# A change to a kernel

A Trainium2 kernel in raw Bass. Each change is traced through the code before it is run; then its result is given, and at the end why.

## The inputs

From the reference program:

~~~python
D_MODEL = 1024
BATCH = 1
SEQ = 256
DEPTH = 2
D_MIX = D_MODEL
D_CONV = D_MIX // 4
D_POOL = D_MIX // 4
D_ATTN = D_MIX // 2
N_HEADS = 4
HEAD_DIM = D_ATTN // (2 * N_HEADS)
V_DIM = 2 * HEAD_DIM
CONV_WIDTH = 31
POOL_WINDOWS = (2, 4, 8, 16)
N_POOL_GROUPS = len(POOL_WINDOWS)
POOL_GROUP_DIM = D_POOL // N_POOL_GROUPS
D_FF = 256 * ((8 * D_MODEL // 3 + 255) // 256)
D_IN = 2 * D_CONV + D_POOL + 3 * D_ATTN
Q_BLOCK = 128
NORM_EPS = 1e-6
GRID_W = 64
CTX_LEN = 256
N_EVEN = (DEPTH + 1) // 2
N_ODD = DEPTH // 2
EPS = 1e-6
FOURIER_GROUPS = 4
FOURIER_GROUP_DIM = 128
FOURIER_WIDTH = FOURIER_GROUPS * FOURIER_GROUP_DIM
CONV_GROUPS = 4
CONV_WIDTH_2 = 512
CONV_K = 3
EVEN_IN = FOURIER_WIDTH + 3 * CONV_WIDTH_2
EVEN_OUT = FOURIER_WIDTH + CONV_WIDTH_2
N_HEADS_2 = 16
N_KV_HEADS = 4
GQA_GROUP = N_HEADS_2 // N_KV_HEADS
HEAD_DIM_2 = 64
Q_DIM = N_HEADS_2 * HEAD_DIM_2
KV_DIM = N_KV_HEADS * HEAD_DIM_2
QKV_OUT = Q_DIM + 2 * KV_DIM
WINDOW = 128
ATT_BLOCK = 128
def setup_inputs(seed=0):
    out = dict(first_inputs(seed))
    for name, value in second_inputs(seed + 1).items():
        if name != "x":
            out[name + "_2"] = value
    return out
def setup_inputs(seed=0):
    import zlib
    import numpy as np
    out = dict(_drawn_inputs(seed))
    spreads = {}
    factors = {'ffn1_norm': 2.698,
     'conv_dw_bias': 2.738,
     'conv_ln_gain': 4.008,
     'conv_ln_bias': 4.471,
     'q_norm': 3.2,
     'k_norm': 3.308,
     'attn_subln': 3.243,
     'ffn2_norm': 3.976,
     'ctx_2': 2.675,
     'b_mod_2': 2.793,
     'norm_mix_g_2': 4.798,
     'norm_ffn_g_2': 12.941,
     'q_norm_g_2': 45.084,
     'k_norm_g_2': 51.369,
     'sink_logit_2': 8.0,
     'b_router_g_2': 34.945,
     'b_router_e_2': 50.732}
    for name, (base, spread) in spreads.items():
        noise = np.random.default_rng([zlib.crc32(name.encode()), seed]).standard_normal(out[name].shape)
        drawn = base * np.exp(spread * noise) if base else spread * noise
        out[name] = __import__('jax').numpy.asarray(drawn.astype(out[name].dtype))
    for name, factor in factors.items():
        out[name] = (out[name] * factor).astype(out[name].dtype)
    return out
~~~

## The kernel

This version passes the check below. Parts that the changes do not touch are left out, as marked.

~~~python
from contextlib import ExitStack
import concourse.bass as bass
import numpy as np
from concourse import mybir
ALU = mybir.AluOpType
ACT = mybir.ActivationFunctionType
X = mybir.AxisListType.X
F32 = mybir.dt.float32
F32R = mybir.dt.float32r
U32 = mybir.dt.uint32
I32 = mybir.dt.int32
P = 128
D = 1024
KD = D // P
SEQ = 256
DEPTH = 2
# ... lines 17 to 20 left out
BANK = 512
# ... lines 22 to 35 left out
EXPERTS = 32
# ... lines 37 to 40 left out
TILES = (4, 2)
BLK = 64
EXTRA = (16, 8)
BLOCKS = tuple(EXPERTS + e for e in EXTRA)
# ... lines 45 to 56 left out
def const_table():
    cols, at = [], {}
    def put(name, a):
        a = np.asarray(a, np.float32).reshape(P, -1)
        at[name] = (sum(c.shape[1] for c in cols), a.shape[1])
        cols.append(a)
    i = np.arange(P)
# ... lines 64 to 70 stand in the diff
    t = np.arange(SEQ)
    freq = (np.float32(10000.0) ** (-np.arange(16, dtype=np.float32) / np.float32(16))).astype(np.float32)
    pos = np.stack([t // 64, t % 64], -1).astype(np.float32)
    ang = (pos[:, :, None] * freq).astype(np.float32).astype(np.float64)
    for name, f in (("cos", np.cos), ("sin", np.sin)):
        put(name, f(ang).reshape(2, P, 32).transpose(1, 0, 2))
# ... lines 77 to 79 left out
    put("dft_l", np.concatenate([np.cos(w) * s, np.sin(w) * s], 1).reshape(2, P, 2 * SEQ).transpose(1, 0, 2))
    dist = np.abs(t[:, None] - t[None, :])
    put("window", np.where(dist <= 128, 0.0, -BIG).reshape(2, P, SEQ).transpose(1, 0, 2))
    put("ndist", (-dist).reshape(2, P, SEQ).transpose(1, 0, 2))
# ... lines 84 to 88 left out
    put("band", band.reshape(4, 2, P, SEQ).transpose(2, 1, 0, 3))
    return np.ascontiguousarray(np.concatenate(cols, 1)), at
def build(nc, A, out):
    G0 = panel_plan()
    _, CA = const_table()
    lam_init = [0.8 - 0.6 * float(np.exp(-0.3 * l)) for l in range(DEPTH)]
# ... lines 95 to 101 stand in the diff
            return ctx.enter_context(nc.sbuf_tensor(name, shape, dt))
        def sem(name):
            return ctx.enter_context(nc.semaphore(name))
        raw = sb("raw", [P, RAW, KD * PC])
        w_hi = sb("w_hi", [P, SPLIT, KD * PC], F32R)
        w_lo = sb("w_lo", [P, SPLIT, KD * PC], F32R)
        t_hi = sb("t_hi", [P, T_COLS], F32R)
        t_lo = sb("t_lo", [P, T_COLS], F32R)
        xres = sb("x_rows", [P, 4, D])
        W = sb("work", [P, R3 + 6144])
        K = sb("consts", [P, CA["resident"][1]])
        ones = sb("ones", [P, P])
        ones_c = sb("ones_over_256", [P, P])
        early = sb("mod_sums_then_router_w", [P, MOD_Q])
        router_w = early[:, 0:DEPTH * KD * NLOG].rearrange("p (l k n) -> p l k n", l=DEPTH, k=KD)
        router_b = sb("router_b", [P, DEPTH, NLOG])
        rows2 = sb("rows2", [P, 2 * HD + HEADS2])
        conv2_w = sb("conv2_w", [P, 4, 3])
        extra_used = sb("extra_blocks", [1, 8], I32)
        eps = sb("eps", [P, 1])
        ss = sb("sum_squares", [P, 64])
        std = sb("std", [P, 64])
# ... lines 124 to 133 stand in the diff
        def k(name):
            a, n = CA[name]
            return K[:, a:a + n]
        def w(a, n):
# ... lines 138 to 140 left out
        def gain(n):
            return w(R3 + 1024 if n < 7 else R1 + 1024 if n == 7 else R1 + 2048, D)
# ... lines 143 to 167 left out
        cols1 = sb("cols1", [P, DEPTH, 2 * CONV_W + 8])
        lam = sb("lam", [P, 8])
        m1 = sb("row_stats", [P, 2, 8])
# ... lines 171 to 200 left out
        ysb = w(R1 + 1024, 1024).rearrange("p (b n) -> p b n", b=2)
        yg = [w(a, 2048).rearrange("p (c n) -> p c n", c=2) for a in (R0, R0 + 2048, R1, R2)]
# ... lines 203 to 231 left out
        r_sl = r(2544, 2, 4)
# ... lines 233 to 238 left out
        r_blk = r(2816, 8, 48)
        r_onehot = r(256, 8, BLK)
# ... lines 241 to 245 left out
        expert_done = sem("expert_panel_done")
# ... lines 247 to 338 left out
        xg_landed = [[sem(f"gathered_{m}_{i}") for i in range(2)] for m in range(DEPTH)]
# ... lines 340 to 345 left out
        y_copied = sem("expert_out_copied")
        y_stored = [sem(f"expert_out_stored_{i}") for i in range(2)]
        ex_landed = [sem(f"extra_raw_landed_{m}") for m in range(DEPTH)]
        ex_gathered = [sem(f"extra_gathered_{m}") for m in range(DEPTH)]
# ... lines 350 to 355 left out
        ex_act = [sem(f"extra_activated_{m}") for m in range(DEPTH)]
        ex_done = [sem(f"extra_block_done_{m}") for m in range(DEPTH)]
        ex_y = [sem(f"extra_out_copied_{m}") for m in range(DEPTH)]
# ... lines 359 to 365 stand in the diff
        TILE0 = [sum(NORMS[:n]) for n in range(13)]
        BANK0 = [2 * t for t in TILE0]
        gain_src = []
        for l in range(DEPTH):
            gain_src += [A["ffn1_norm"][l], A["mix_norm"][l], A["ffn2_norm"][l], A["post_norm"][l]]
        for l in range(DEPTH):
            gain_src += [A["norm_mix_g_2"][l], A["norm_ffn_g_2"][l]]
# ... lines 373 to 378 left out
        MAIN = 6 * EXPERTS
# ... lines 380 to 399 left out
        def _(sp):
            def load(p, j, src, down=False):
                if j in (G0["odd"], G0["odd"] + 1, G0["odd"] + 2, G0["odd"] + 3):
                    sp.wait_ge(expert_done, MAIN - 6 + j - G0["odd"] + 1)
                elif j >= RAW:
                    sp.wait_ge(w_ready, p - RAW + 1)
                dst, landed_in, _ = raw_slot(j)
                sp.dma_start(dst.rearrange("p (k n) -> p k n", k=2 if down else KD), src).then_inc(landed_in, 16)
            def cols(wt, c0):
                return wt.rearrange("(k p) n -> p k n", p=P)[:, :, bass.ds(c0, PC)]
            def rows(wt, k0):
                return wt.rearrange("(k p) n -> p k n", p=P)[:, bass.ds(k0, 2), :]
            sp.dma_start(xres[:, 0:2, :], A["x"][0].rearrange("(t p) d -> p t d", p=P)).then_inc(x_landed, 16)
            def mod_load(f, kk):
                l, c0 = divmod(f * MOD_COLS, 6 * D)
                sp.wait_ge(mod_free, KD * f + kk + 1)
                sp.dma_start(mod_raw, A["w_mod_2"][l][bass.ds(kk * P, P), c0:c0 + MOD_COLS]).then_inc(mod_landed, 16)
            def ffn(f, wg, wu, wd):
# ... lines 418 to 425 left out
                if f % 2:
                    sp.wait_ge(x_ready, 2 * f)
                with sp.Fori(0, 2) as i:
# ... lines 429 to 437 left out
            for l in range(DEPTH):
                ffn(2 * l, A["ffn1_w_gate"][l], A["ffn1_w_up"][l], A["ffn1_w_down"][l])
                panels(f"in{l}", A["w_in"][l], range(0, 9 * PC, PC))
                panels(f"out{l}", A["w_out"][l], range(0, 4 * PC, PC))
                ffn(2 * l + 1, A["ffn2_w_gate"][l], A["ffn2_w_up"][l], A["ffn2_w_down"][l])
            def moe(m):
                w1, w3 = (A[n][m].rearrange("e (p k) n -> p e (k n)", k=KD) for n in ("w1_2", "w3_2"))
                w2 = A["w2_2"][m].rearrange("e (p c) n -> p e (c n)", c=4)
                def part(wt, e, h):
                    return wt[:, bass.ds(e, 1), h * 2048:(h + 1) * 2048]
                def expert_load(y, x, src):
                    sp.wait_ge(expert_done, MAIN * m + y - RAW_UP + 1)
                    sp.dma_start(expert_raw(m, x).rearrange("p (a n) -> p a n", a=1), src).then_inc(expert_landed[x], 16)
                def first_load(x, src):
                    if x < RAW:
                        sp.wait_ge(w_ready, SPLIT_PANELS[m] + x - RAW + 1)
                    else:
                        sp.wait_ge(row_ready, TILE0[10 + 2 * m])
                    sp.dma_start(expert_raw(m, x).rearrange("p (a n) -> p a n", a=1), src).then_inc(expert_landed[x], 16)
# ... lines 457 to 469 left out
                with sp.Fori(2, EXPERTS) as e:
# ... lines 471 to 473 left out
                def extra_loads(e):
                    for j in range(4):
                        sp.dma_start(expert_raw(m, j).rearrange("p (a n) -> p a n", a=1),
                                     part((w1, w3)[j % 2], e, j // 2)).then_inc(ex_landed[m], 16)
                    for h in range(2):
                        sp.dma_start(expert_raw(m, 4 + h).rearrange("p (a n) -> p a n", a=1),
                                     part(w2, e, h)).then_inc(ex_landed[m], 16)
                sp.wait_ge(table_ready, m + 1)
                used = sp.value_load(extra_used[0:1, 0:1], min_val=0, max_val=EXTRA[m])
                with sp.If(used > 0):
                    sp.wait_ge(expert_done, MAIN * (m + 1))
                    extra_loads(sp.value_load(extra_id[0:1, 0:1], min_val=0, max_val=EXPERTS - 1))
                    with sp.Fori(1, EXTRA[m]) as i:
                        e = sp.value_load(extra_id[0:1, bass.ds(i, 1)], min_val=0, max_val=EXPERTS - 1)
                        sp.wait_ge(ex_done[m], i)
                        extra_loads(e)
                    sp.wait_ge(ex_done[m], EXTRA[m])
                    sp.drain()
                with sp.Else():
                    sp.drain()
            panels("even", A["w_in_even_2"][0], range(0, 8 * PC, PC))
            panels("even_out", A["w_out_even_2"][0], range(0, 4 * PC, PC))
            moe(0)
            panels("odd", A["w_qkv_2"][0], range(0, 6 * PC, PC))
            panels("odd_out", A["w_o_2"][0], range(0, 4 * PC, PC))
            moe(1)
        @block.tensor
        def _(pe):
            def product(dst, a, b, start, stop):
                pe.matmul(dst, a[0], b[0], start=start, stop=False)
                pe.matmul(dst, a[0], b[1], start=False, stop=False)
                return pe.matmul(dst, a[1], b[0], start=False, stop=stop)
# ... lines 506 to 523 left out
            def mod_product(f, u, kk, bank):
                pe.wait_ge(act_ready, FF_UNITS * f + u)
                pe.wait_ge(mod_landed, 16 * (KD * f + kk) + 16)
                for a, n in ((0, BANK), (BANK, MOD_Q - BANK)):
                    for q in range(4):
                        mm = pe.matmul(ps[32 * q:32 * q + 32, bank + a // BANK, 0:n], cond[:, kk, :],
                                       mod_raw[:, q * MOD_Q + a:q * MOD_Q + a + n], start=True, stop=True)
                mm.then_inc(mod_free, 1)
            def ffn(f, n):
# ... lines 533 to 535 left out
                def gate_up(u, j, par, mk=None):
                    for half in range(2):
                        if half and mk is not None:
                            mod_product(f, u, mk, 6 - 2 * par)
                        p = p0 + (3 * u - 1 if j else 0) + half
                        pe.wait_ge(w_ready, p + 1)
                        wt = hi3(slot(p0 + j + half))
                        for c in range(2):
                            for kk in range(KD):
                                mm = product(ps[:, 4 + 2 * par + c, half * PC:(half + 1) * PC],
# ... lines 546 to 548 left out
                def ffn_down(u, p, j, par, start=False, stop=False):
# ... lines 550 to 552 left out
                    for c in range(2):
                        for t in range(2):
                            for half in range(2):
                                mm = product(ps[:, 2 * t + half, :], T(AT + (2 * par + c) * 256 + t * P, P),
                                             at(wt, slice(None), c, slice(half * BANK, (half + 1) * BANK)),
# ... lines 558 to 571 left out
            def mix1(l):
# ... lines 573 to 587 left out
                for half in range(2):
                    rows_product(p + 3 + half, hT, 2, lambda t: ps[:, 3 + t, half * 256:half * 256 + 256])
                for half in range(2):
                    rows_product(p + 5 + half, hT, 2, lambda t: ps[:, 5 + t, half * 256:half * 256 + 256])
# ... lines 592 to 608 left out
                for half in range(2):
                    rows_product(p + 7 + half, hT, 2, lambda t: ps[:, (7, 0)[t], half * 256:half * 256 + 256])
# ... lines 611 to 615 left out
                for i, src in enumerate((qn, kn)):
                    pe.wait_ge(qkn_ready, 2 * l + i + 1)
                    for t in range(2):
                        for h in range(4):
                            mm = pe.transpose(ps[:, 3 + 2 * i + t, h * P:(h + 1) * P],
                                              src[:, t * 512 + h * P:t * 512 + (h + 1) * P], ident)
# ... lines 622 to 692 left out
            def even():
# ... lines 694 to 696 left out
                for half in range(2):
                    rows_product(p + half, hT4, 4, lambda t: ps[:, t, half * 256:half * 256 + 256])
                def chans(pp, b0):
                    pe.wait_ge(w_ready, pp + 1)
                    for c in range(2):
                        for kk in range(KD):
                            mm = product(ps[:, b0 + c, :], at(hi3(slot(pp)), slice(None), kk, slice(c * P, (c + 1) * P)),
# ... lines 704 to 740 left out
            def moe(m):
                nt, n = TILES[m], 9 + 2 * m
                nb, b0 = BLOCKS[m], EXPERTS * m
# ... lines 744 to 757 left out
                    for u in range(min(t + 1, nt)):
                        mm = pe.matmul(ps[:, 1, t * 32:(t + 1) * 32], tri if u == t else ones[:, :], r_mem[:, u, :],
                                       start=u == 0, stop=u == min(t, nt - 1))
# ... lines 761 to 767 stand in the diff
                    rows = xg[0:BLK, par, :].rearrange("s (p k) -> s k p", k=KD)
                    for kk in range(KD):
                        mm = pe.transpose(ps[:, par, kk * BLK:(kk + 1) * BLK], rows[:, kk, :], ident[0:BLK, 0:BLK])
                    return mm
                def up_half(par, h, w1, w3):
                    for j in range(4):
                        kk = 4 * h + j
                        first = pe.matmul(ps[0:BLK, 2 + par, :], xT[:, par, kk * BLK:(kk + 1) * BLK],
                                          w1[:, j * BANK:(j + 1) * BANK], start=kk == 0, stop=kk == KD - 1)
                        mm = pe.matmul(ps[BLK:P, 2 + par, :], xT[:, par, kk * BLK:(kk + 1) * BLK],
                                       w3[:, j * BANK:(j + 1) * BANK], start=kk == 0, stop=kk == KD - 1)
                    return first, mm
# ... lines 780 to 784 left out
                def down_half(par, h, w2):
                    for j in range(2):
                        c = 2 * h + j
                        for half in range(2):
                            mm = pe.matmul(ps[BLK * half:BLK * half + BLK, 6 + par, :], am[:, par, c * BLK:(c + 1) * BLK],
                                           w2[:, j * D + half * BANK:j * D + (half + 1) * BANK], start=c == 0, stop=c == 3)
                    return mm
                def turn_rows(b, par):
                    if isinstance(b, int):
                        pe.wait_ge(xg_landed[m][par], 8 * (b - par) + 16)
# ... lines 795 to 797 left out
                def up_of(b, par, y):
                    pe.wait_ge(xT_ready, b0 + b + 1)
                    for h in range(2):
                        if h and not isinstance(b, int):
                            pe.wait_ge(xg_landed[m][1 - par], 8 * (b + par) + 16)
# ... lines 803 to 806 left out
                        first, mm = up_half(par, h, expert_raw(m, x1), expert_raw(m, x3))
                        first.then_inc(expert_done, 1)
                        mm.then_inc(expert_done, 1)
                def down_of(b, par, y, fresh=False):
                    pe.wait_ge(mact_ready, b0 + b + 1)
                    if not fresh:
                        pe.wait_ge(y_copied, b0 + b - 1)
                    for h in range(2):
                        x = down_slot(y, h)
                        pe.wait_ge(expert_landed[x], count(EXPERTS - 1 if y == EXPERTS - 1 else b + 1))
                        down_half(par, h, expert_raw(m, x)).then_inc(expert_done, 1)
                def turn_up(b, par):
                    pe.wait_ge(gu_ready, b0 + b + 1)
                    turn_gu(par).then_inc(gt_ready, 1)
                def block_of(b, par, last=False, fresh=False):
                    up_of(b, par, None)
                    if not last:
                        turn_rows(b + 1, 1 - par)
                    down_of(b - 1, 1 - par, None, fresh)
                    turn_up(b, par)
# ... lines 827 to 830 left out
                block_of(1, 1, fresh=m == 0)
                block_of(2, 0, fresh=m == 0)
                block_of(3, 1)
                with pe.Fori(2, EXPERTS // 2 - 1) as i:
                    for v in range(2):
                        block_of(2 * i + v, v)
                block_of(EXPERTS - 2, 0)
                block_of(EXPERTS - 1, 1, last=True)
                down_of(EXPERTS - 1, 1, EXPERTS - 1)
                used = pe.value_load(extra_used[0:1, 0:1], min_val=0, max_val=EXTRA[m])
                with pe.If(used > 0):
                    pe.wait_ge(y_copied, b0 + EXPERTS)
                    with pe.Fori(0, EXTRA[m]) as i:
                        pe.wait_ge(ex_gathered[m], 16 * i + 16)
                        rows = xg[0:BLK, 0, :].rearrange("s (p k) -> s k p", k=KD)
                        for kk in range(KD):
                            mm = pe.matmul(ps[:, 0, kk * BLK:(kk + 1) * BLK], rows[:, kk, :], ident[0:BLK, 0:BLK],
# ... lines 848 to 860 left out
                        pe.wait_ge(ex_y[m], i + 1)
# ... lines 862 to 926 left out
        def _(act):
            def load(dst, src, s):
                act.dma_start(dst, src).then_inc(s, 16)
            def consts(name):
                a, n = CA[name]
                return A["consts"][:, a:a + n]
            def split(p, j=None, i12=0):
                j = p if j is None else j
                src, landed_in, count = raw_slot(j)
# ... lines 936 to 938 left out
                act.copy(slot(j)[0], src).then_inc(w_hi_ready, 1)
# ... lines 940 to 942 left out
            load(cond[:, :, 0:2], A["cond_cols"], cond_landed)
            load(w(R3 + 2048, 512), consts("ndist"), const_landed)
            load(xres[:, 2:4, :].rearrange("p a b -> p (a b)"), consts("band"), const_landed)
            load(w(R3 + 2560, 1024), A["rows1"].partition_broadcast(P), const_landed)
            act.wait_ge(ones_ready, 1)
            for half in range(2):
                load(pool_bd[64 * half:64 * half + 64, :, :, 64 * half:64 * half + 64].rearrange("p l c n -> p (l c) n"),
                     A["pool_w"].rearrange("l (c h) i o -> h i (l c) o", h=2)[half], const_landed)
            load(cols1[:, :, :], A["cols1"], const_landed)
            load(router_b[:, :, :].rearrange("p l n -> p (l n)"), A["router_b"].partition_broadcast(P), const_landed)
            load(rows2[:, :], A["rows2"].partition_broadcast(P), const_landed)
            load(conv2_w[:, :, :], A["conv2_cols"], const_landed)
# ... lines 955 to 958 left out
            def norm(n, mid=None):
# ... lines 960 to 965 left out
                for t in range(nt // 2, nt):
                    act.activation(hrow[:, t, :], xres[:, t, :], ACT.Square, scale=D ** -0.5, accum_out=ss[:, t:t + 1])
# ... lines 968 to 974 left out
                for j in range(2 * NORMS[n]):
                    act.wait_ge(tr_ready, BANK0[n] + j + 1)
                    act.copy(t_hi[:, j * BANK:(j + 1) * BANK], ps[:, j, :]).then_inc(hT_hi, 1)
                if n < 7:
                    load(gain(n + 1), gain_src[n + 1].partition_broadcast(P), gain_landed)
            def ffn(f):
# ... lines 981 to 990 left out
                with act.Fori(0, 2) as i:
# ... lines 992 to 997 left out
            def mix1(l):
# ... lines 999 to 1011 left out
                act.activation(sqt, psf[:, 3 * BANK:5 * BANK], ACT.Square).then_inc(sq_ready, 1)
# ... lines 1013 to 1017 left out
                act.activation(sqt, psf[:, 5 * BANK:7 * BANK], ACT.Square).then_inc(sq_ready, 1)
# ... lines 1019 to 1087 left out
            def load_taps(l):
                for c in range(2):
                    load(tapw[c].rearrange("p q j m -> p (q j m)"), A["tap_blocks"][l, c], taps_landed)
            load_taps(0)
            def spread_rows(l, v, dst, streams, landed_in):
                for s in streams:
                    a = (6 * l + v) * D
                    load(dst[:, s, :], mod_dram[s, a:a + D].partition_broadcast(P), landed_in)
            def norm_rows(n):
                l, v = divmod(n - 8, 2)
                streams = (0, 1)[:NORMS[n] // 2]
                load(gain(n), gain_src[n].partition_broadcast(P), modb_landed)
                spread_rows(l, 3 * v + 1, sc_rows, streams, modb_landed)
# ... lines 1101 to 1108 stand in the diff
                norm(4 * l + 2, mid=G0[f"ffn{2 * l + 1}"] + 1)
                if l == 1:
                    act.wait_ge(mod_stored, 64 * 2)
                    load(xres[:, 2:4, :], A["ctx_2"][0].rearrange("(t p) d -> p t d", p=P), x_landed)
# ... lines 1113 to 1150 left out
            def moe(m):
                nt, n = TILES[m], 9 + 2 * m
                b0 = EXPERTS * m
                streams = (0, 1)[:nt // 2]
                act.wait_ge(router_landed, 16)
                for h, half in enumerate((t_hi, t_lo)):
                    a = act.copy(half[:, T_ROUTER:T_ROUTER + 8 * NLOG].rearrange("p (k s n) -> p k s n", k=4, s=2)[:, :, 0, :],
# ... lines 1158 to 1168 left out
                def rows_T(b, par):
                    act.wait_ge(xgt_ready, b0 + b + 1)
                    act.copy(xT[:, par, :], ps[:, par, :]).then_inc(xT_ready, 1)
                def up_copy(b, par):
                    act.wait_ge(expert_done, MAIN * m + (6 * b + 2 if not isinstance(b, int) or b else 4))
                    act.copy(gusb[:, par, :], ps[:, 2 + par, :]).then_inc(gu_ready, 1)
                def gate_half(par):
                    return ps[:, 4 + par, :].rearrange("p (c s n) -> p c s n", c=4, s=2)[:, :, 0, :]
                def tanh(b, par):
# ... lines 1178 to 1207 stand in the diff
                        act.wait_ge(ex_xgt[m], i + 1)
                        act.copy(xT[:, 0, :], ps[:, 0, :]).then_inc(ex_xT[m], 1)
                        act.wait_ge(ex_up[m], i + 1)
                        act.copy(gusb[:, 0, :], ps[:, 2, :]).then_inc(ex_gu[m], 1)
# ... lines 1212 to 1231 stand in the diff
                p = G0["odd"]
                act.wait_ge(x_ready, 10)
                spread_rows(1, 2, g_rows, (0,), gate_landed)
# ... lines 1235 to 1241 left out
                act.activation(sq2, psf[:, 0:4 * BANK], ACT.Square).then_inc(sq_ready, 1)
# ... lines 1243 to 1279 left out
                for b in range(4):
                    act.copy(t_hi[:, b * BANK:(b + 1) * BANK], ps[:, 4 + b, :]).then_inc(ao_hi, 1)
# ... lines 1282 to 1291 left out
        def _(dve):
            def spread(v, shape):
                return v.unsqueeze(len(shape) - 1).to_broadcast(shape)
            def rest(dst, src, hi):
                return dve.tensor_tensor(dst, src, hi.bitcast(F32), ALU.subtract)
# ... lines 1297 to 1309 left out
            def silu_times(dst, tanh, g, u):
                dve.scalar_tensor_tensor(tanh, tanh, 1.0, g, ALU.add, ALU.mult)
                dve.drain()
                return dve.scalar_tensor_tensor(dst, tanh, 0.5, u, ALU.mult, ALU.mult)
# ... lines 1314 to 1330 left out
            def norm(n, nt, modulated=False, rows_out=True):
                for t in range(nt // 2):
                    dve.tensor_tensor_reduce(hrow[:, t, :], xres[:, t, :], xres[:, t, :], 1 / D, 0.0,
# ... lines 1334 to 1342 left out
                for t in range(nt):
                    dst = hrow[:, t, :] if rows_out else xres[:, t, :]
                    if modulated:
                        dve.scalar_tensor_tensor(dst, xres[:, t, :], rs[:, t:t + 1], sc_rows[:, t // 2, :], ALU.mult, ALU.mult)
                        dve.drain()
                        dve.tensor_tensor(dst, dst, sh_rows[:, t // 2, :], ALU.add).then_inc(row_ready, 1)
                    else:
                        h = dve.scalar_tensor_tensor(dst, xres[:, t, :], rs[:, t:t + 1], gain(n), ALU.mult, ALU.mult)
                        if rows_out:
                            h.then_inc(row_ready, 1)
                if not rows_out:
                    dve.drain().then_inc(x_ready, 1)
            def hT_rest(n, mid=None):
                if mid is not None:
                    split(mid)
                for j in range(2 * NORMS[n]):
                    dve.wait_ge(hT_hi, BANK0[n] + j + 1)
                    a = slice(j * BANK, (j + 1) * BANK)
                    rest(t_lo[:, a], ps[:, j, :], t_hi[:, a]).then_inc(hT_lo, 1)
            def residual(last_panel, scale):
                dve.wait_ge(panel_done, last_panel)
                for t in range(2):
                    dve.scalar_tensor_tensor(xres[:, t, :], psf[:, 2 * t * BANK:(2 * t + 2) * BANK], scale,
                                             xres[:, t, :], ALU.mult, ALU.add)
                dve.drain().then_inc(x_ready, 1)
            def ffn(f):
                p0 = G0[f"ffn{f}"]
                def mod_add(kk, bank):
                    dve.wait_ge(mod_free, KD * f + kk + 2)
                    dve.tensor_tensor(early[:, :], early[:, :], psf[:, bank * BANK:bank * BANK + MOD_Q],
# ... lines 1373 to 1391 left out
                with dve.Fori(0, 2) as i:
# ... lines 1393 to 1398 left out
            def head_norm(src, dst, nh, gain_row, scale, count, mid):
# ... lines 1400 to 1404 left out
                d3 = dst.rearrange("p (h n) -> p h n", n=HD)
                dve.tensor_tensor(d3, src.rearrange("p (h n) -> p h n", n=HD), spread(rs[:, 0:nh], [P, nh, HD]), ALU.mult)
# ... lines 1407 to 1409 left out
            def mix1(l):
# ... lines 1411 to 1425 left out
                head_norm(psf[:, 3 * BANK:5 * BANK], qn, 16, r1[:, 0:HD], HD ** -0.5, 2 * l + 1, p + 8)
                split(p + 9)
                dve.drain()
                head_norm(psf[:, 5 * BANK:7 * BANK], kn, 16, r1[:, HD:2 * HD], 1.0, 2 * l + 2, p + 10)
# ... lines 1430 to 1511 left out
            for l in range(DEPTH):
# ... lines 1513 to 1521 left out
                norm(4 * l + 3, 2, rows_out=False)
            def gated_residual(last_panel, nt, gate_rows):
                dve.wait_ge(gate_landed, gate_rows)
                dve.wait_ge(panel_done, last_panel)
                for t in range(nt):
                    dve.tensor_tensor(prod, psf[:, 2 * t * BANK:(2 * t + 2) * BANK], g_rows[:, t // 2, :], ALU.mult)
# ... lines 1528 to 1573 left out
            def first_max(v, nt, width, mx, eq, cand, oh):
# ... lines 1575 to 1577 left out
                dve.tensor_tensor(eq, v, spread(mx, [P, nt, width]), ALU.is_equal)
# ... lines 1579 to 1583 left out
                dve.tensor_tensor(oh, cand, spread(r_s[:, 15, 0:nt], [P, nt, width]), ALU.is_equal)
                dve.drain()
            def moe(m):
                nt, n, nb, b0, nx = TILES[m], 9 + 2 * m, BLOCKS[m], EXPERTS * m, EXTRA[m]
                dve.wait_ge(router_hi, m + 1)
                for h, half in enumerate((t_hi, t_lo)):
                    v = half[:, T_ROUTER:T_ROUTER + 8 * NLOG].rearrange("p (k s n) -> p k s n", k=4, s=2)
# ... lines 1591 to 1637 left out
                dve.scalar_tensor_tensor(more, iota[:, 1:2 * nt].unsqueeze(1).to_broadcast([P, EXPERTS, 2 * nt - 1]), float(BLK),
# ... lines 1639 to 1644 left out
                src, dst = r_t1, r_xs
                for sh in (1, 2, 4, 8, 16):
                    dve.tensor_copy(dst[:, 0:sh], src[:, 0:sh])
                    dve.tensor_tensor(dst[:, sh:], src[:, sh:], src[:, 0:EXPERTS - sh], ALU.add)
                    dve.drain()
                    src, dst = dst, src
                incl = src
                excl = dst
                dve.tensor_tensor(excl, incl, r_nx, ALU.subtract)
# ... lines 1654 to 1656 left out
                dve.tensor_scalar(r_shift, r_shift, float(EXPERTS - 1), float(BLK), ALU.add, ALU.mult)
# ... lines 1658 to 1660 left out
                dve.scalar_tensor_tensor(sl, pos, float(BLK), bc(r_shift), ALU.is_ge, ALU.mult)
# ... lines 1662 to 1664 left out
                dve.scalar_tensor_tensor(sl, bc(iota[:, 0:32]), float(BLK), sl, ALU.mult, ALU.add)
                dve.drain()
                for kk, oh in enumerate((oh1, oh2)):
                    dve.tensor_tensor(cand, oh, sl, ALU.mult)
                    dve.drain()
                    dve.tensor_reduce(r_sl[:, kk, 0:nt], cand, X, ALU.add)
# ... lines 1671 to 1677 stand in the diff
                    dve.tensor_scalar(r_ini[:, kk, 0:nt], r_sli[:, kk, 0:nt], BLK - 1, None, ALU.bitwise_and)
                dve.drain()
                for kk in range(2):
                    dve.tensor_copy(r_blkf[:, kk, 0:nt], r_blki[:, kk, 0:nt])
                    dve.tensor_copy(r_inf[:, kk, 0:nt], r_ini[:, kk, 0:nt])
                dve.drain()
                for kk in range(2):
                    for t in range(nt):
# ... lines 1686 to 1692 stand in the diff
                bx = lambda v: v.unsqueeze(1).to_broadcast([P, nx, EXPERTS])
                dve.tensor_tensor(ex, ix, bx(excl), ALU.is_ge)
                dve.tensor_tensor(ex2, ix, bx(incl), ALU.is_lt)
                dve.drain()
                dve.tensor_tensor(ex, ex, ex2, ALU.mult)
                dve.drain()
                dve.tensor_tensor(ex, ex, bx(iota[:, 0:32]), ALU.mult)
                dve.drain()
                dve.tensor_reduce(r_exid[:, 0:nx], ex, X, ALU.add)
                dve.drain()
# ... lines 1703 to 1709 stand in the diff
                    return v[:, :, 0, :], v[:, :, 1, :]
                def activate(par):
                    g, u = gate_up(par)
                    q = lambda v: v[:, par, :].rearrange("p (c n) -> p c n", c=4)
                    return silu_times(q(am), q(sgm), g, u)
                def act_rows(b, par):
                    dve.wait_ge(mtanh_ready, b0 + b + 1)
                    activate(par).then_inc(mact_ready, 1)
# ... lines 1718 to 1724 stand in the diff
                    act_rows(b, par)
                act_rows(0, 0)
                block_of(1, 1, fresh=m == 0)
                block_of(2, 0, fresh=m == 0)
                block_of(3, 1)
                with dve.Fori(2, EXPERTS // 2) as i:
                    for v in range(2):
                        block_of(2 * i + v, v)
# ... lines 1733 to 1745 stand in the diff
                if m == 0:
                    split(G0["odd"])
                    split(G0["odd"] + 1)
                dve.wait_ge(gate_landed, GATE[2 * m + 1])
                for t in range(nt):
                    y1, y2 = yg[t][:, 0, :], yg[t][:, 1, :]
# ... lines 1752 to 1779 left out
            def odd():
# ... lines 1781 to 1844 left out
                for b in range(4):
                    dve.wait_ge(ao_hi, 4 + b + 1)
                    a = slice(b * BANK, (b + 1) * BANK)
# ... lines 1848 to 1854 left out
        @block.gpsimd
        def _(pool):
            def moe(m):
# ... lines 1858 to 1893 stand in the diff
                    for q in range(4):
                        pool.dma_start(zrep[32 * sh:32 * sh + 32, :, q, :],
                                       zpad[32 * q:32 * q + 32, :, sh:sh + ZW]).then_inc(zrep_landed, 16)
            def mod_bias(f):
                l, c0 = divmod(f * MOD_COLS, 6 * D)
                for q in range(4):
                    pool.dma_start(early[32 * q:32 * q + 2, :],
                                   A["b_mod_2"][l, c0 + q * MOD_Q:c0 + (q + 1) * MOD_Q].partition_broadcast(2)
# ... lines 1902 to 1919 left out
            pool.dma_start(router_w, A["router_w"]).then_inc(router_landed, 16)
            moe(0)
            moe(1)
INPUTS = ["x", "ffn1_norm", "ffn1_w_gate", "ffn1_w_up", "ffn1_w_down", "mix_norm", "w_in", "pool_w", "w_out",
          "ffn2_norm", "ffn2_w_gate", "ffn2_w_up", "ffn2_w_down", "post_norm", "ctx_2", "w_mod_2", "b_mod_2",
          "norm_mix_g_2", "norm_ffn_g_2", "w_in_even_2", "w_out_even_2", "w_qkv_2", "w_o_2", "w1_2", "w3_2", "w2_2"]
def kernel(**inputs):
# ... lines 1927 to 1929 left out
    I = {n: np.asarray(v) for n, v in inputs.items()}
# ... lines 1931 to 1934 left out
    a["cols1"] = np.ascontiguousarray(np.concatenate(
        [taps, cols(I["conv_dw_bias"]), cols(I["conv_ln_gain"]), cols(I["conv_ln_bias"]), cols(I["pool_scale"])],
        axis=2).transpose(1, 0, 2))
    step = np.pad(I["conv_dw"], ((0, 0), (0, 4 * TAP_STEPS - CONV_W), (0, 0))).reshape(L, TAP_STEPS, 4, 2, 4, 32)
    blocks = np.zeros((L, 2, 4, 32, 4, TAP_STEPS, 32), np.float32)
    i = np.arange(32)
    blocks[:, :, :, i, :, :, i] = step.transpose(5, 0, 3, 2, 4, 1)
    a["tap_blocks"] = np.ascontiguousarray(blocks.reshape(L, 2, P, 4 * TAP_STEPS * 32))
    a["rows1"] = np.ascontiguousarray(np.concatenate(
        [I["q_norm"], I["k_norm"], I["lambda_q1"], I["lambda_k1"], I["lambda_q2"], I["lambda_k2"],
         I["attn_subln"]], axis=1).reshape(-1))
# ... lines 1946 to 1949 left out
    a["router_w"] = np.ascontiguousarray(
        np.concatenate([I["w_router_g_2"], I["w_router_e_2"]], axis=2).reshape(L, KD, P, NLOG).transpose(2, 0, 1, 3))
    a["router_b"] = np.ascontiguousarray(
        np.concatenate([I["b_router_g_2"], I["b_router_e_2"]], axis=1).reshape(-1))
# ... lines 1954 to 1957 left out
    aps = {n: nc.dram_tensor(f"in_{n}", v.shape, mybir.dt.from_np(v.dtype), kind="ExternalInput").ap()
           for n, v in a.items()}
    out = nc.dram_tensor("out", (1, SEQ, D), F32, kind="ExternalOutput").ap()
# ... lines 1961 to 1963 left out
~~~

## The check

Each version is built for the chip and then run in the instruction-level simulator with its race detector on. The run must end, and the outputs must be finite and agree with the reference within bounds. A version can fail by a data race, a semaphore race, a deadlock, NaN or inf, wrong values, a read of memory that it has not written, or a refusal by the build. The simulator fills memory that was never written with NaN and refuses most reads of bytes that still belong to an earlier tile.

## Change 1, to the kernel above

~~~diff
--- before.py
+++ after.py
@@ -64,7 +64,8 @@
     put("ident", np.eye(P))
     put("tri", i[:, None] < i[None, :])
     put("iota", np.broadcast_to(i, (P, P)))
-    put("tokid", i[:, None] + P * np.arange(4)[None, :])
+    put("tokid", 2 * (i[:, None] + P * (np.arange(8) % 4)[None, :]) + (np.arange(8) // 4)[None, :] - 4096)
+    put("halfid", 8192 + (i >= BLK))
     w = 2 * np.pi * (np.outer(i, i) % P) / P
     put("dft_c", np.cos(w))
     put("dft_ns", -np.sin(w))
@@ -95,7 +96,7 @@
     slopes = [float(np.exp2(np.float32(-8.0 * (h + 1) / HEADS))) for h in range(HEADS)]
     mod_dram = nc.dram_tensor("mod_rows", (2, 2 * 6 * D), F32, kind="Internal").ap()
     h_dram = nc.dram_tensor("router_rows", (4 * P, D), F32, kind="Internal").ap()
-    y_dram = nc.dram_tensor("expert_rows", (BLOCKS[0] * BLK, D), F32, kind="Internal").ap()
+    y_dram = nc.dram_tensor("expert_rows", (4 * P * 4, BANK), F32, kind="Internal").ap()
     R0, R1, R2, R3 = 0, 4096, 4096 + 3072, 4096 + 3072 + 3456
     with ExitStack() as ctx:
         def sb(name, shape, dt=F32):
@@ -124,10 +125,11 @@
         rs = sb("rstd", [P, 64])
         var = sb("variance", [P, 64])
         rt = sb("rstd_error", [P, 64])
-        slot_id = sb("slot_of_token", [P, 4, 2], U32)
         gates = sb("gates", [P, 2, 4])
         table = sb("token_of_slot", [P, BLOCKS[0]], U32)
         table_col = sb("token_of_slot_col", [P, 2], U32)
+        rows_table = sb("row_of_slot", [P, BLOCKS[0]], U32)
+        rows_col = sb("row_of_slot_col", [P, 2], U32)
         extra_id = sb("extra_expert", [P, EXTRA[0]], I32)
         ps = ctx.enter_context(nc.psum_tensor("ps", [P, 8, BANK], F32))
         psf = ps[:, :, :].rearrange("p b c -> p (b c)")
@@ -359,7 +361,6 @@
         ex_stored = [sem(f"extra_out_stored_{m}") for m in range(DEPTH)]
         yg_landed = [sem(f"expert_rows_landed_{i}") for i in range(4)]
         y1_ready = sem("first_expert_weighted")
-        extra_filled = sem("extra_rows_filled")
         combined = sem("tile_combined")
         out_stored = sem("out_stored")
         NORMS = [2, 2, 2, 0, 2, 2, 2, 0, 4, 4, 4, 2]
@@ -761,7 +762,9 @@
                 mm.then_inc(pos_ready, 1)
                 pe.wait_ge(onehot_ready, m + 1)
                 for i in range(2 * nt):
-                    mm = pe.matmul(ps[0:BLK, 2, 0:nb], r_onehot[:, i, :], r_blk[:, i, 0:nb], start=i == 0, stop=i == 2 * nt - 1)
+                    for half in range(2):
+                        mm = pe.matmul(ps[BLK * half:BLK * half + BLK, 2, 0:nb], r_onehot[:, i, :], r_blk[:, i, 0:nb],
+                                       start=i == 0, stop=i == 2 * nt - 1)
                 mm.then_inc(tps_ready, 1)
                 pe.wait_ge(table_ready, m + 1)
                 def turn(par):
@@ -1101,8 +1104,6 @@
                 spread_rows(l, 3 * v, sh_rows, streams, modb_landed)
             for l in range(DEPTH):
                 norm(4 * l)
-                if l == 1:
-                    act.dma_start(y_dram[EXPERTS * BLK:, :], A["w_out"][0][0:EXTRA[0] * BLK, :]).then_inc(extra_filled, 16)
                 ffn(2 * l)
                 norm(4 * l + 1, mid=G0[f"in{l}"] + 2)
                 mix1(l)
@@ -1178,30 +1179,19 @@
                     act.wait_ge(gt_ready, b0 + b + 1)
                     act.activation(sgm[:, par, :].rearrange("p (c n) -> p c n", c=4), gate_half(par), ACT.Tanh,
                                    scale=0.5).then_inc(mtanh_ready, 1)
-                def out_rows(row0, par):
-                    return [(y_dram[bass.ds(row0, BLK), half * BANK:(half + 1) * BANK], ysb[BLK * half:BLK * half + BLK, par, :])
-                            for half in range(2)]
-                def store(b, par):
-                    act.wait_ge(y_copied, b0 + b + 1)
-                    for dst, src in out_rows(b * BLK, par):
-                        act.dma_start(dst, src).then_inc(y_stored[par], 16)
-                def block_of(b, par, last=False, stored=True):
+                def block_of(b, par, last=False):
                     up_copy(b, par)
                     if not last:
                         rows_T(b + 1, 1 - par)
                     tanh(b, par)
-                    if stored:
-                        store(b - 1, 1 - par)
                 rows_T(0, 0)
-                block_of(0, 0, stored=False)
+                block_of(0, 0)
                 block_of(1, 1)
                 with act.Fori(1, EXPERTS // 2 - 1) as i:
                     for v in range(2):
                         block_of(2 * i + v, v)
                 block_of(EXPERTS - 2, 0)
                 block_of(EXPERTS - 1, 1, last=True)
-                store(EXPERTS - 1, 1)
-                act.wait_ge(extra_filled, 16)
                 used = act.value_load(extra_used[0:1, 0:1], min_val=0, max_val=EXTRA[m])
                 with act.If(used > 0):
                     with act.Fori(0, EXTRA[m]) as i:
@@ -1212,20 +1202,24 @@
                         act.wait_ge(ex_gt[m], i + 1)
                         act.activation(sgm[:, 0, :].rearrange("p (c n) -> p c n", c=4), gate_half(0), ACT.Tanh,
                                        scale=0.5).then_inc(ex_tanh[m], 1)
-                        act.wait_ge(ex_y[m], i + 1)
-                        for dst, src in out_rows((i + EXPERTS) * BLK, 0):
-                            act.dma_start(dst, src).then_inc(ex_stored[m], 16)
+                    act.wait_ge(ex_stored[m], 16 * EXTRA[m])
                     act.drain()
                 with act.Else():
                     act.drain()
+                act.wait_ge(expert_done, MAIN * (m + 1))
                 if m == 0:
-                    act.wait_ge(expert_done, MAIN)
                     act.wait_ge(mod_stored, 64 * 4)
                     norm_rows(10)
+                for par in range(2):
+                    act.wait_ge(y_stored[par], 8 * (b0 + EXPERTS))
+                for t in range(nt):
+                    act.dma_start(yg[t].rearrange("p c n -> p (c n)"),
+                                  y_dram.rearrange("(r c) n -> r (c n)", c=4)[t * P:(t + 1) * P, :]).then_inc(yg_landed[t], 16)
+                if m == 0:
                     split(G0["odd"])
                     split(G0["odd"] + 1)
                 for t in range(nt):
-                    act.wait_ge(yg_landed[t], 32 * (m + 1))
+                    act.wait_ge(yg_landed[t], 16 * (m + 1))
                     y1 = yg[t][:, 0, :]
                     act.activation(y1, y1, ACT.Copy, scale=gates[:, 0, t:t + 1]).then_inc(y1_ready, 1)
             def odd():
@@ -1671,7 +1665,6 @@
                     dve.drain()
                 for kk in range(2):
                     dve.tensor_copy(r_sli[:, kk, 0:nt], r_sl[:, kk, 0:nt])
-                    dve.tensor_copy(slot_id[:, 0:nt, kk], r_sl[:, kk, 0:nt])
                 dve.drain()
                 for kk in range(2):
                     dve.tensor_scalar(r_blki[:, kk, 0:nt], r_sli[:, kk, 0:nt], 6, None, ALU.logical_shift_right)
@@ -1686,7 +1679,7 @@
                         i = kk * nt + t
                         dve.tensor_scalar(r_onehot[:, i, :], iota[:, 0:BLK], r_inf[:, kk, t:t + 1], None, ALU.is_equal)
                         dve.tensor_scalar(r_blk[:, i, 0:nb], iota[:, 0:nb], r_blkf[:, kk, t:t + 1],
-                                          k("tokid")[:, t:t + 1], ALU.is_equal, ALU.mult)
+                                          k("tokid")[:, 4 * kk + t:4 * kk + t + 1], ALU.is_equal, ALU.mult)
                 dve.drain().then_inc(onehot_ready, 1)
                 ix = spread(iota[:, 0:nx], [P, nx, EXPERTS])
                 ex, ex2 = r_ex[:, 0:nx, :], r_ex2[:, 0:nx, :]
@@ -1703,7 +1696,9 @@
                 dve.tensor_copy(extra_id[:, 0:nx], r_exid[:, 0:nx])
                 dve.tensor_copy(extra_used[0:1, 0:1], incl[0:1, EXPERTS - 1:EXPERTS])
                 dve.wait_ge(tps_ready, m + 1)
-                dve.tensor_copy(table[0:BLK, 0:nb], ps[0:BLK, 2, 0:nb])
+                dve.tensor_scalar(rows_table[:, 0:nb], ps[:, 2, 0:nb], 2.0, k("halfid"), ALU.mult, ALU.add)
+                dve.drain()
+                dve.tensor_scalar(table[0:BLK, 0:nb], rows_table[0:BLK, 0:nb], 2, None, ALU.logical_shift_right)
                 dve.drain().then_inc(table_ready, 1)
                 def gate_up(par):
                     v = ps[:, 4 + par, :].rearrange("p (c s n) -> p c s n", c=4, s=2)
@@ -1718,7 +1713,7 @@
                 def out_rows(b, par, done, fresh=False):
                     dve.wait_ge(expert_done, MAIN * m + done)
                     if not fresh:
-                        dve.wait_ge(y_stored[par], 16 * (b0 + b - par))
+                        dve.wait_ge(y_stored[par], 8 * (b0 + b - par))
                     dve.tensor_copy(ysb[:, par, :], ps[:, 6 + par, :]).then_inc(y_copied, 1)
                 def block_of(b, par, fresh=False):
                     out_rows(b - 1, 1 - par, 6 * b + 4, fresh)
@@ -1733,13 +1728,13 @@
                 out_rows(EXPERTS - 1, 1, MAIN)
                 used = dve.value_load(extra_used[0:1, 0:1], min_val=0, max_val=EXTRA[m])
                 with dve.If(used > 0):
-                    dve.wait_ge(y_stored[0], 16 * (b0 + EXPERTS))
+                    dve.wait_ge(y_stored[0], 8 * (b0 + EXPERTS))
                     with dve.Fori(0, EXTRA[m]) as i:
                         dve.wait_ge(ex_tanh[m], i + 1)
                         activate(0).then_inc(ex_act[m], 1)
                         dve.wait_ge(ex_done[m], i + 1)
                         dve.tensor_copy(ysb[:, 0, :], ps[:, 6, :]).then_inc(ex_y[m], 1)
-                        dve.wait_ge(ex_stored[m], 32 * i + 32)
+                        dve.wait_ge(ex_stored[m], 16 * i + 16)
                     dve.drain()
                 with dve.Else():
                     dve.drain()
@@ -1858,36 +1853,53 @@
                 nt, b0 = TILES[m], EXPERTS * m
                 pool.wait_ge(table_ready, m + 1)
                 pool.wait_ge(h_stored, 64 if m == 0 else 96)
-                def rows_of(b, par):
+                def rows_in(b, par):
                     pool.tensor_copy(table_col[0:BLK, par:par + 1], table[0:BLK, bass.ds(b, 1)])
                     pool.drain()
                     return pool.indirect_dma_start(out=xg[0:BLK, par, :], out_offset=None, in_=h_dram,
-                                                   in_offset=bass.IndirectOffsetOnAxis(ap=table_col[0:BLK, par:par + 1], axis=0))
+                                                   in_offset=bass.IndirectOffsetOnAxis(ap=table_col[0:BLK, par:par + 1], axis=0),
+                                                   bounds_check=nt * P - 1, oob_is_err=False)
+                def rows_out(b, par):
+                    pool.tensor_copy(rows_col[:, par:par + 1], rows_table[:, bass.ds(b, 1)])
+                    pool.drain()
+                    return pool.indirect_dma_start(out=y_dram, in_=ysb[:, par, :], in_offset=None,
+                                                   out_offset=bass.IndirectOffsetOnAxis(ap=rows_col[:, par:par + 1], axis=0),
+                                                   bounds_check=4 * nt * P - 1, oob_is_err=False)
                 def gather(b, par, first=False):
                     if not first:
                         pool.wait_ge(xgt_ready, b0 + b - 1)
-                    rows_of(b, par).then_inc(xg_landed[m][par], 16)
+                    rows_in(b, par).then_inc(xg_landed[m][par], 16)
+                def scatter(b, par, first=False):
+                    pool.wait_ge(y_copied, b0 + b + 1)
+                    if not first:
+                        pool.wait_ge(y_stored[1 - par], 8 * (b0 + b + par) + (0 if par else 0))
+                    rows_out(b, par).then_inc(y_stored[par], 16)
                 gather(0, 0, True)
                 gather(1, 1, True)
-                with pool.Fori(1, EXPERTS // 2) as i:
+                gather(2, 0)
+                scatter(0, 0, first=m == 0)
+                gather(3, 1)
+                scatter(1, 1)
+                with pool.Fori(2, EXPERTS // 2) as i:
                     gather(2 * i, 0)
+                    scatter(2 * i - 2, 0)
                     gather(2 * i + 1, 1)
+                    scatter(2 * i - 1, 1)
+                scatter(EXPERTS - 2, 0)
+                scatter(EXPERTS - 1, 1)
                 used = pool.value_load(extra_used[0:1, 0:1], min_val=0, max_val=EXTRA[m])
                 with pool.If(used > 0):
                     pool.wait_ge(xgt_ready, b0 + EXPERTS)
+                    for par in range(2):
+                        pool.wait_ge(y_stored[par], 8 * (b0 + EXPERTS))
                     with pool.Fori(0, EXTRA[m]) as i:
-                        rows_of(i + EXPERTS, 0).then_inc(ex_gathered[m], 16)
-                        pool.wait_ge(ex_stored[m], 32 * i + 32)
+                        rows_in(i + EXPERTS, 0).then_inc(ex_gathered[m], 16)
+                        pool.wait_ge(ex_y[m], i + 1)
+                        rows_out(i + EXPERTS, 0).then_inc(ex_stored[m], 16)
+                        pool.wait_ge(ex_stored[m], 16 * i + 16)
                     pool.drain()
                 with pool.Else():
                     pool.drain()
-                for par in range(2):
-                    pool.wait_ge(y_stored[par], 16 * (b0 + EXPERTS))
-                for t in range(nt):
-                    for kk in range(2):
-                        pool.indirect_dma_start(out=yg[t][:, kk, :], out_offset=None, in_=y_dram,
-                                                in_offset=bass.IndirectOffsetOnAxis(ap=slot_id[:, t, kk:kk + 1], axis=0)
-                                                ).then_inc(yg_landed[t], 16)
             def spread_glu(l):
                 pool.wait_ge(z_ready, l + 1)
                 for sh in range(4):
~~~

### Trace

1. Hunks in order.
- `tokid` grows to 8 columns and `halfid` (1 column) is new.
- `y_dram` becomes (2048, 512).
- `slot_id` goes; `rows_table` and `rows_col` come; `extra_filled` goes.
- The PE table product writes both 64-partition halves of bank 2.
- ACT loses the fill of `y_dram` and all its stores, and gains plain loads of `yg` with `yg_landed` at 16 per load.
- DVE builds `rows_table` and `table`; its `y_stored` counts halve, and `ex_stored` drops to 16 per trip.
- Pool gathers with bounds, scatters `ysb` to `y_dram`, and no longer gathers `yg`.

2. Table arithmetic. A filled slot gets 2·tok + kk − 4096 from `tokid` column 4·kk + t; an empty slot gets 0. `rows_table` = 2·v + 8192 + half. Filled: 4·tok + 2·kk + half, from 0 (tok 0, kk 0, half 0) to 2047 (tok 511, kk 1, half 1). Empty: 8192 or 8193. All are small exact integers in fp32. `table` shifts the lower 64 partitions right by 2, giving tok, or 2048 when empty. The bounds 511 and 2047 (m=0) or 255 and 1023 (m=1) skip only empty slots. A drain separates the two DVE operations, and the shift runs on an integer table.

3. Table product. Outputs `ps[0:64,2,0:nb]` and `ps[64:128,2,0:nb]` are two groups open at once in one bank. Can one `start` clear the other? The Trainium skill's PSUM page makes the zero region bank × written quadrants; quadrants 0-1 and 2-3 are disjoint. `tps_ready` sits on the last matmul, and matmuls complete in order. Closed.

4. Layout. `ysb` partition 64·half + slot holds columns half·512 onward, because `down_half` writes `ps[BLK * half:...]`. Its index has the same half from `halfid`. `y_dram` viewed `"(r c) n -> r (c n)"`, c=4, is [512, 2048] with order kk, half, n. That matches `yg[t]` [P, 2, 1024] flattened. Each token's kk=0 and kk=1 rows are each written once, so all 512 (or 256) token rows read are filled.

5. Scatter counts. `scatter(0,0)` at m=0 waits `y_copied` ≥ 1 only. `scatter(1,1)` waits `y_stored[0]` ≥ 8·2 = 16, which is block 0. `scatter(2,0)` waits `y_stored[1]` ≥ 16, block 1. `scatter(17,1)` waits `y_stored[0]` ≥ 144, nine even blocks 0..16. `scatter(31,1)` waits 256, all 16 even blocks. At m=1, `scatter(0,0)` waits `y_stored[1]` ≥ 256. So one scatter is in flight at a time, and a shared count cannot be met by a mixture. `+ (0 if par else 0)` adds nothing.

6. Reuse of `ysb` and `rows_col`. DVE's `out_rows(2,0)` waits `y_stored[0]` ≥ 16; `out_rows(3,1)` waits `y_stored[1]` ≥ 8·2 = 16. The fresh cases are blocks 0 and 1 of m=0, with no earlier reader. Pool overwrites `rows_col[par]` after `y_copied` for that block, itself behind the earlier store on that parity.

7. Does Pool order cause a cycle? Pool runs gather 0,1,2, scatter 0, gather 3, scatter 1, then for i=2 gather 4, scatter 2, gather 5, scatter 3, ending with scatters 30 and 31. Scatter b needs DVE's copy of b in block b+1, which needs PE's `down_of(b)`; before that PE runs `turn_rows(b+2)`, needing gather b+2. Gather b+2 stands just before scatter b. PE's later need, gather b+3, falls in block b+2. DVE's copy of b needs scatter b−2, already issued. No cycle.

8. ACT lost `store`, whose `y_copied` wait also held ACT behind DVE. May `tanh(b)` overwrite `sgm[par]` while DVE still reads block b−2? `tanh(b)` waits `gt_ready` b+1, from PE's `turn_up(b)`, which follows `down_of(b-1)` with `mact_ready` ≥ b0 + b. DVE has then finished b−1 and hence b−2. `rows_T(b+1)` overwrites `xT[1-par]` after `up_copy(b)` saw 6b+2, which counts the up products through b. `gusb[par]` is read by the turn that `gt_ready` reported. All ordered without the store.

9. `yg` loads. `yg[2]` at R1..R1+2048 overlaps `ysb` at R1+1024. ACT first waits `expert_done` MAIN·(m+1), both `y_stored` ≥ 8·(b0+32), and in the If `ex_stored` ≥ 16·EXTRA. Writers and readers of `ysb` are past, and PE is past its expert operands. `yg_landed` gets 16 per load, waited at 16·(m+1); t = 0, 1 see one load per m, t = 2, 3 only m=0. DVE's later waits before `y2` are left out; ACT's `y1_ready` can carry the order.

10. Extra loop. Pool gathers, waits `ex_y` i+1, scatters, waits 16i+16; DVE waits the same count before its next copy. PE waits `ex_y` each trip. Single transfer in flight, no early count. ACT without the inner `ex_y` wait is held by `ex_xgt` and `ex_gt`.

11. Skipped gather rows. An empty slot now leaves the old `xg` row. Can it be unwritten, with NaN spreading through the identity product to other slots? The definition of `xg` is left out, as are its earlier users; nothing printed shows unwritten bytes. If the row is finite, zeros of the identity keep it out of other slots, and its own result is skipped on output. Later blocks hold earlier gathered rows in the slots that an earlier block on that parity filled. This remains the doubtful place.

12. m=1 scatters overwrite `y_dram` read by m=0 loads. ACT waited `yg_landed`, then `y1_ready` feeds DVE, which later raises `table_ready` 2 that Pool awaits. New operands are SBUF or DRAM for Pool, and U32 indices are written under `rows_col` and `table_col` before use. Growth is about 190 bytes per partition, a small amount.

13. Nothing printed leads to a failure. The riskiest access is the read of unfilled `xg` rows, whose base is unseen; next is the `ysb` scatter, closed by `pool.wait_ge(y_stored[1 - par], ...)` and `y_copied`. The forecast is a pass, with a residue for NaN or unwritten bytes in `xg`.

Verdict before the run: it passes the check (chance of passing: 72 in 100).

### Result

The version failed with a data race.

~~~text
RaceCondition: Single-core race (core 0)
WRITE(extra_blocks) without proper synchronization with prior op READ(extra_blocks) which is Pool_sequencer instruction #463, but this WRITE is only synchronized with Pool_sequencer instructions through #462.
Prior Instruction I-16522 :  PL TensorLoad out=[R[Pool_tmp_load_extra_blocks_16521]] in=[dt.int32@extra_blocks_set:[[8, 1], [1, 1]]] 
Current Instruction I-16200 : DVE TensorCopy out=[dt.int32@extra_blocks_set:[[8, 1], [1, 1]]] in=[dt.float32@work_set+8575:[[16768, 1], [1, 1]]] 
~~~

## Trying a fix

The message names `extra_blocks`, the buffer of `extra_used`. The prior operation is Pool's `value_load`, Pool_sequencer #463; the current one is DVE's `tensor_copy` into `extra_used`. DVE is synchronized with Pool only through #462. Evidently this is DVE in `moe(1)` against Pool's read in `moe(0)`. Before the change, Pool issued the `yg` gathers after that read, so `yg_landed`, ACT and `y1_ready` carried it to DVE. The change moved those loads to ACT. Pool's last signal with no extra blocks is now `scatter(EXPERTS - 1, 1)`, issued before the read. A repair can put a Pool signal that DVE's chain already awaits behind the read. Loading before the last scatter does so through `y_stored[1]`, without a new semaphore. Pool's table reads already precede scatters.

~~~diff
--- before.py
+++ after.py
@@ -1887,6 +1887,6 @@
                     scatter(2 * i - 1, 1)
                 scatter(EXPERTS - 2, 0)
+                used = pool.value_load(extra_used[0:1, 0:1], min_val=0, max_val=EXTRA[m])
                 scatter(EXPERTS - 1, 1)
-                used = pool.value_load(extra_used[0:1, 0:1], min_val=0, max_val=EXTRA[m])
                 with pool.If(used > 0):
                     pool.wait_ge(xgt_ready, b0 + EXPERTS)
~~~

Pool has already waited `table_ready`, so the earlier read sees the new value. The last scatter follows it, ACT waits `y_stored[1]` at 8·(b0 + 32), and `y1_ready` reaches DVE before its next write. No count or allocation changes. The loaded register must survive one scatter, which uses constant indices. The remaining risk is a fault later in `moe(1)` that the race hid, such as skipped rows of `xg` or a semaphore order. Chance of passing: 83 in 100.

The patched version passed the check.

The run confirms that no race or later fault remains in the check; the patched version was not run on a chip. The patch cures the fault: the load now precedes a scatter whose completion ACT awaits. It keeps the whole change and only puts the last scatter's issue behind the load. The load could also stand right after Pool's `table_ready` wait. That `y1_ready` holds DVE rests on left-out lines; the pass agrees with it. The other place for the load was not run.

## Why change 1 failed

The deciding rule is in the message: a write must be ordered after an earlier read of the same bytes. A completion does not order what its engine does after issuing that operation. Before the change the Pool gathers that followed the load, awaited by ACT on `yg_landed`, protected the word. In the taken branch `ex_stored` would still do so, so the run likely took Else, where only `pool.drain()` follows.

On a chip nothing in the failing code orders the pair, and a wrong count would steer Pool's branch. But Pool reads right after issuing the scatter, while all of `odd` comes before the write. Harm is possible in principle, not run.

The trace in hindsight. No step visited `extra_used`. Step 1 recorded that Pool "no longer gathers `yg`"; what those gathers' completions ordered besides `yg` was never asked.

Step 12 came nearest: "ACT waited `yg_landed`, then `y1_ready` feeds DVE, which later raises `table_ready` 2 that Pool awaits." That closes the `y_dram` reuse, in the direction towards Pool. The opposite direction, from Pool's last read to DVE's next write, was not tested.

The printed code showed the gap: the Else after Pool's `value_load` makes no increment, and the DVE copy writes the fixed column `0:1` for both values of `m`.

The recounted orders in steps 5 and 7 hold. Step 11's doubt about unfilled `xg` rows concerns code that the patched version leaves as it was, and its run met no NaN there. Step 13's "Nothing printed leads to a failure" was false.

To carry over. When a change takes an engine's last signalling instructions away, list every read that engine still makes after its last remaining increment, register loads of a branch count included, and find what orders the next write of those bytes.
